# A change to a kernel

A Trainium2 kernel in raw Bass. Each change is traced through the code before it is run; then its result is given, and at the end why.

## The inputs

From the reference program:

~~~python
D_MODEL = 1024
BATCH = 1
SEQ = 128
DEPTH = 2
DEC_BATCH = 1
DEC_SEQ = 256
PAST_LEN = 128
GRID_W = 64
N_MIXERS = 2
N_CONV_LAYERS = (DEPTH + 1) // 2
N_DN_LAYERS = DEPTH // 2
D_FF = 2816
CONV_WIDTH = 31
DN_HEADS = 8
DN_DK = 128
DN_DV = 128
DN_QK = DN_HEADS * DN_DK
DN_VD = DN_HEADS * DN_DV
DN_PROJ = 2 * DN_QK + 2 * DN_VD + 4 * DN_HEADS
DN_SHORT_CONV = 3
DN_CHUNK = 64
N_MOD = 9
DEEPNORM_ALPHA = (2.0 * DEPTH) ** 0.25
DEEPNORM_BETA = (8.0 * DEPTH) ** -0.25
LN_EPS = 1e-5
kernel_name = "hybrid_conv_deltanet_flow_step"
_drawn_inputs = setup_inputs
def setup_inputs(seed: int = 0) -> dict:
    key = jax.random.key(seed)
    ks = jax.random.split(key, 32)
    f32 = jnp.float32
    nrm = lambda i, shape, s: jax.random.normal(ks[i], shape, f32) * s
    d = D_MODEL
    dt = jnp.exp(jax.random.uniform(ks[24], (N_DN_LAYERS, 2, DN_HEADS), f32, np.log(1e-3), np.log(1e-1)))
    return {
        "x_prompt": nrm(0, (BATCH, SEQ, d), 1.0),
        "x_sample": nrm(1, (DEC_BATCH, DEC_SEQ, d), 1.0),
        "state_delta": nrm(2, (DEC_BATCH, N_DN_LAYERS, 2, DN_HEADS, DN_DK, DN_DV), 0.3),
        "c": nrm(3, (DEC_BATCH, d), 1.0),
        "c_ctx": nrm(4, (d,), 1.0),
        "w_mod": nrm(5, (DEPTH, d, N_MOD * d), 0.5 * d ** -0.5),
        "b_mod": nrm(6, (DEPTH, N_MOD * d), 0.02),
        "ln_g": 1.0 + nrm(7, (DEPTH, 3, d), 0.02),
        "ln_b": nrm(8, (DEPTH, 3, d), 0.02),
        "ffn_w_in": nrm(9, (DEPTH, 2, d, 2 * D_FF), d ** -0.5),
        "ffn_w_out": nrm(10, (DEPTH, 2, D_FF, d), DEEPNORM_BETA * D_FF ** -0.5),
        "cv_w1": nrm(11, (N_CONV_LAYERS, d, 2 * d), d ** -0.5),
        "cv_b1": nrm(12, (N_CONV_LAYERS, 2 * d), 0.02),
        "cv_dw": nrm(13, (N_CONV_LAYERS, CONV_WIDTH, d), CONV_WIDTH ** -0.5),
        "cv_dwb": nrm(14, (N_CONV_LAYERS, d), 0.02),
        "cv_ln_g": 1.0 + nrm(15, (N_CONV_LAYERS, d), 0.02),
        "cv_ln_b": nrm(16, (N_CONV_LAYERS, d), 0.02),
        "cv_w2": nrm(17, (N_CONV_LAYERS, d, d), DEEPNORM_BETA * d ** -0.5),
        "cv_b2": nrm(18, (N_CONV_LAYERS, d), 0.02),
        "dn_w_in": nrm(19, (N_DN_LAYERS, d, DN_PROJ), d ** -0.5),
        "dn_conv": nrm(20, (N_DN_LAYERS, DN_SHORT_CONV, 2 * DN_QK + DN_VD), DN_SHORT_CONV ** -0.5),
        "dn_a_log": jnp.log(jax.random.uniform(ks[21], (N_DN_LAYERS, 2, DN_HEADS), f32, 1.0, 16.0)),
        "dn_dt_bias": jnp.log(jnp.expm1(dt)),
        "dn_norm_g": 1.0 + nrm(22, (N_DN_LAYERS, DN_DV), 0.02),
        "dn_w_out": nrm(23, (N_DN_LAYERS, DN_VD, d), DEEPNORM_BETA * DN_VD ** -0.5),
    }
def setup_inputs(seed=0):
    import zlib
    import numpy as np
    out = dict(_drawn_inputs(seed))
    spreads = {}
    factors = {'cv_b1': 8.0,
     'cv_dwb': 8.0,
     'cv_ln_g': 31.196,
     'cv_ln_b': 30.938,
     'cv_b2': 8.0,
     'dn_norm_g': 58.929}
    for name, (base, spread) in spreads.items():
        noise = np.random.default_rng([zlib.crc32(name.encode()), seed]).standard_normal(out[name].shape)
        drawn = base * np.exp(spread * noise) if base else spread * noise
        out[name] = __import__('jax').numpy.asarray(drawn.astype(out[name].dtype))
    for name, factor in factors.items():
        out[name] = (out[name] * factor).astype(out[name].dtype)
    return out
~~~

## The kernel

This version passes the check below. Parts that the changes do not touch are left out, as marked.

~~~python
import numpy as np
import concourse.bass as bass
from concourse import mybir
F32 = mybir.dt.float32
F32R = mybir.dt.float32r
ACT = mybir.ActivationFunctionType
ALU = mybir.AluOpType
ds = bass.ds
P = 128
D = 1024
KC = D // P
DEPTH = 2
DFF = 2816
FC = DFF // P
TP, TS = 128, 256
T = TP + TS
NT = T // P
GW = 64
TAPS = 31
H = 8
ALPHA = (2.0 * DEPTH) ** 0.25
LN_EPS = 1e-5
GROUPS = ((0, 0, TP), (1, TP, T))
RING = 4
DN_BLOCKS = 32
UNITS = (2 * FC + 3 * KC, 2 * KC + KC, 2 * FC + 3 * KC, 2 * FC + 3 * KC, DN_BLOCKS + KC, 2 * FC + 3 * KC)
UNIT0 = tuple(sum(UNITS[:s]) for s in range(6))
FFN_THIRDS = ((0, 8), (8, 15), (15, 22))
COL_BMOD = (0, P)
COL_LNG, COL_LNB = 72, P + 72
COL_DW = 2 * P
COL_C = 3 * P + 120
COL_DNCONV = 4 * P
COL_B1, COL_DWB, COL_CLNG, COL_CLNB, COL_B2, COL_CCTX = (4 * P + n for n in (72, 88, 96, 104, 112, 120))
MOD_FIRST = 2
MOD_BESIDE_IN = {0: 3, 2: 1}
MOD_IN_NORM = {0: 2, 1: 2, 2: 2, 3: 1, 4: 1}
MOD_BESIDE_GLU = 2
MOD_IN_CONV_NORM = 2
MOD_COLS = 32
MW = D // 4
BASE_LEVEL = 4
BASE = 1 << BASE_LEVEL
SYSTEMS = 2 * NT * H
def program(nc, x_prompt, x_sample, state_delta, c, c_ctx, w_mod, b_mod, ln_g, ln_b, ffn_w_in, ffn_w_out,
# ... lines 46 to 50 left out
    with ctx:
        def sb(name, shape, dt=F32, where=ctx):
            return where.enter_context(nc.sbuf_tensor(name, shape, dt))
        def sem(name):
            return ctx.enter_context(nc.semaphore(name))
        x = sb("x", [P, KC, T])
        r = sb("r", [P, KC, T])
        h_hi = sb("h_hi", [P, KC, T], F32R)
        h_lo = sb("h_lo", [P, KC, T], F32R)
        h_full = sb("h_full", [P, 4, T])
# ... lines 61 to 65 left out
        h_scale = sb("h_scale", [P, KC, 2])
        h_shift = sb("h_shift", [P, KC, 2])
# ... lines 68 to 99 left out
        with ExitStack() as region:
            HALF = TAPS // 2
            GR = TS // GW
# ... lines 103 to 155 left out
        SCAN = ((0, 1, 2), (0, 2, 1))
        LEVELS = 7
        UPPER = LEVELS - BASE_LEVEL
# ... lines 159 to 171 left out
        update = o_all[0:SYSTEMS].rearrange("m a t -> m (a t)")[:, P * BASE:P * BASE + (P // BASE) * (BASE // 2) ** 2]
        def every_other(ap, n, side):
            if len(ap.shape) == 2:
                return ap.rearrange("p (a s c) -> p a s c", s=2, c=1 << n)[:, :, side]
            return ap.rearrange("p t (a s c) -> p t a s c", s=2, c=1 << n)[:, :, :, side]
        bank = [ctx.enter_context(nc.psum_tensor(f"bank{n}", [P, 512], F32)) for n in range(8)]
# ... lines 178 to 180 left out
        def systems_ps(ps):
            return ps[:, 0:T].rearrange("p (t h c) -> p t h c", t=NT, h=H)
        def u_bank(k, d):
            return bank[2 + d] if k != 1 else bank[d]
# ... lines 185 to 206 left out
        r_scaled = sem("r_scaled")
# ... lines 208 to 217 left out
        folded = sem("folded")
        x_ready = sem("x_ready")
        h_ready = sem("h_ready")
        h_hi_ready = sem("h_hi_ready")
        h_lo_ready = sem("h_lo_ready")
# ... lines 223 to 279 left out
        x_set = sem("x_set")
# ... lines 281 to 314 left out
        def norm_of(s):
            return s + (s > 0)
        PE_CHUNK = KC // 2 - 1
        V_TAPS = [(o, tap) for o in range(KC) if o != PE_CHUNK for tap in range(TAPS)]
        V_BESIDE_GLU = 18
        ROW_TAPS = [(o, tap) for o in range(PE_CHUNK) for tap in range(TAPS)]
        ROW_BESIDE_GLU = 8
        def v_taps_done(o):
            return (TAPS + 1) * (o + 1 - (o > PE_CHUNK)) + (2 * GR - 1) * max(0, o + 1 - KC // 2)
        squares_at = [square[:, n] for n in range(4)] + [h_full[:, n] for n in range(4)]
        ADDS = ((0, 1), (2, 3), (0, 2))
        DN_CONSTS = 18 + 6 * UPPER
        SUM_ORDER = [*range(H, 2 * H), *range(H)]
        SQUARES_AT_V = {0: range(0, 4), 1: range(4, 8), 2: range(8, 12), 4: range(12, 16)}
        SOLVE_STEPS = 2 * (BASE - 2) + 1
        GATE_A_BETA = 5
        LAST_UNIT = UNIT0[stages - 1] + UNITS[stages - 1]
        def mod_col(s):
            return 72 * (s // 3) + 24 * (s % 3)
        def ffn_of(s):
            return ffn_w_in[s // 3, (s % 3) // 2], ffn_w_out[s // 3, (s % 3) // 2]
# ... lines 336 to 353 left out
        BEFORE_NORM = 4
        TABLES = (3, 4, 0, 1, 2)
        def early_raw(n):
            return mod_raw[:, n] if n < 4 else mod_early[:, n - 4]
        def in_slices(q):
            return (range(0, 2), *(range(n, n + 1) for n in range(2, KC)), range(0))[q]
        @block.sync
        def _(sp):
            def load_unit(u, slot, src, chunks=8, first=False):
                if not first:
                    sp.wait_ge(w_hi_ready, u - RING + 1)
                    sp.wait_ge(w_lo_ready, u - RING + 1)
                sp.dma_start(w_raw[:, slot, 0:chunks], src).then_inc(w_in[slot], 16)
            def load_mod(g0, i, k):
                sp.wait_ge(mod_used, KC * i + (KC * g0 + k - 3))
                src = w_mod[g0 // 9, k * P:(k + 1) * P, ds(i * D + g0 % 9 * D, D)]
                sp.dma_start(mod_raw[:, k % 4], src).then_inc(mod_in[k % 4], 16)
            def ffn_in_units(s, pair, eighth=0, beside=None, first=False, which=range(4)):
                wv = ffn_of(s)[0].rearrange("(k p) m -> p k m", p=P)
                for j in range(4):
                    col = (j % 2) * DFF + (j // 2) * P
                    if j in which:
                        load_unit(UNIT0[s] + 4 * pair + j, j, wv[:, :, ds(pair * (2 * P) + col, P)], first=first)
                    if beside is not None:
                        for k in {3: (0, 1), 4: (2,), 5: (3,), 6: (4,), 7: (5, 6, 7)}.get(eighth + j, ()):
                            load_mod(mod_in_chunk[s], beside, k)
            def load_norm_slices(groups, part):
                if part == 0:
                    for g in groups[:1]:
                        for k in range(BEFORE_NORM, KC):
                            load_mod(g, 0, k)
                for g in groups[1:]:
                    for k in range(4 * part, 4 * part + 4):
                        load_mod(g, 0, k)
            def load_glu_slice(m):
                load_mod(mod_glu[0], m // KC, m % KC)
            def load_early(g, slices):
                for k in slices:
                    n = KC * g + k
                    src = w_mod[0, k * P:(k + 1) * P, g * D:(g + 1) * D]
                    sp.dma_start(early_raw(n), src).then_inc(mod_early_in[n], 16)
# ... lines 395 to 430 left out
                    def load_first(n):
                        col = n // 4 * (2 * P) + (n % 2) * D + (n % 4 // 2) * P
                        load_unit(u0 + n, n % RING, wv[:, :, col:col + P])
                    def load_second(n):
                        load_unit(u0 + 2 * KC + n, n % RING, wv2[:, :, n * P:(n + 1) * P])
# ... lines 436 to 497 left out
        def _(pool):
            pool.memset(ident[:, :], 0.0).then_inc(consts, 1)
            pool.wait_ge(consts, 1)
            pool.memset(mean_w[:, :], 1.0 / D).then_inc(consts, 1)
            pool.wait_ge(consts, 2)
            pool.memset(eps[:, :], LN_EPS).then_inc(consts, 1)
            pool.wait_ge(consts, 3)
            pool.memset(table[96:P, 0:2, :], 0.0).then_inc(consts, 1)
            pool.wait_ge(consts, 4)
            pool.memset(cond[:, :, :], 0.0).then_inc(consts, 1)
            pool.wait_ge(consts, 5)
            pool.memset(r_sum[:, :], 0.0).then_inc(r_summed, 1)
            pool.wait_ge(r_summed, 1)
            pool.affine_select(out=ident[:, :], in_=ident[:, :], compare_op=ALU.not_equal, fill=1.0, base=0,
                               pattern=[[-1, P]], channel_multiplier=1).then_inc(consts, 1)
            def lower_h(k):
                for o in range(KC):
                    pool.wait_ge(h_hi_ready, KC * k + o + 1)
                    pool.tensor_tensor(h_lo[:, o], h_full[:, o % 4], h_hi[:, o].bitcast(F32), ALU.subtract).then_inc(h_lo_ready, 1)
            def sum_squares(norm):
                for j, (a, b) in enumerate(ADDS):
                    if j < 2:
                        pool.wait_ge(squared, KC * norm + 2 * j + 2)
                    else:
                        pool.wait_ge(sum_g, 3 * norm + 2)
                    pool.tensor_tensor(squares_at[a], squares_at[a], squares_at[b], ALU.add).then_inc(sum_g, 1)
            def conv_on_pool():
                for o in range(PE_CHUNK):
                    out = conv[:, o, TP:T].rearrange("p (g w) -> p g w", w=GW)
                    for tap in range(1, TAPS):
                        n = (TAPS - 1) * o + tap - 1
                        pool.wait_ge(row_tap, n + o + 2)
                        if n:
                            pool.wait_ge(tap_g, n)
                        pool.tensor_tensor(out, out, row_prod[:, n % 4], ALU.add).then_inc(tap_g, 1)
                sum_squares(1)
                for o in range(KC):
                    pool.wait_ge(conv_hi, o + 1)
                    pool.tensor_tensor(h_lo[:, o], conv_full[:, o % 4], h_hi[:, o].bitcast(F32), ALU.subtract).then_inc(conv_lo, 1)
            def delta_on_pool():
                done = [0]
                def each(instruction):
                    done[0] += 1
                    instruction.then_inc(dn_consts, 1)
                    pool.wait_ge(dn_consts, done[0])
# ... lines 543 to 579 left out
                with pool.Fori(0, H) as h:
                    pool.wait_ge(norm_spread, h + 1)
                    for form, m in enumerate((inv, inv_t)):
                        for d in range(2):
                            whole = [P, NT, P // BASE, BASE]
                            last = pool.tensor_tensor(m[:, d].rearrange("p t (b c) -> p t b c", c=BASE),
                                                      base_inv[:, form, d, :, ds(h, 1), :].to_broadcast(whole),
                                                      blocks[:, :].rearrange("p (b c) -> p b c", c=BASE).unsqueeze(1).to_broadcast(whole), ALU.mult)
                    last.then_inc(inv_begun, 1)
                    pool.wait_ge(inv_begun, h + 1)
                    for d in range(2):
                        for t in range(NT):
                            last = pool.tensor_tensor(v_beta[:, d, t:t + 1], v_tok[:, t, ds(h, 1)],
                                                      beta[:, t, ds(h + d * H, 1)].unsqueeze(2).to_broadcast([P, 1, P]), ALU.mult)
                    last.then_inc(v_beta_ready, 1)
                    pool.wait_ge(v_beta_ready, h + 1)
                for o in range(KC):
                    pool.wait_ge(o_hi, o + 1)
                    pool.tensor_tensor(h_lo[:, o], h_full[:, o % 4], h_hi[:, o].bitcast(F32), ALU.subtract).then_inc(o_lo, 1)
                pool.wait_ge(o_gated, 2 * H)
            lower_h(0)
            for s in range(stages):
                if s == 1:
                    pool.wait_ge(mean_ready, s)
                    pool.memset(glu_seq[:, :, :], 0.0).then_inc(pads_ready, 1)
                    pool.wait_ge(pads_ready, 1)
                    pool.memset(glu_row[:, :, :, :], 0.0).then_inc(pads_ready, 1)
                    pool.wait_ge(pads_ready, 2)
                if s:
                    pool.wait_ge(mean_ready, s)
                    pool.memset(r_sum[:, :], 0.0).then_inc(r_summed, 1)
                if s == 4:
                    delta_on_pool()
                pool.wait_ge(x_ready, KC * (s + 1))
                pool.tensor_scalar(r[:, :, :], x[:, :, :], ALPHA, 0.0, ALU.mult, ALU.add).then_inc(r_scaled, 1)
                if s == 1:
                    conv_on_pool()
                for o in range(KC - 1):
                    pool.wait_ge(r_ready, KC * s + o + 2)
                    pool.wait_ge(r_summed, KC * s + o + 1)
                    pool.tensor_tensor(r_sum[:, :], r_sum[:, :], r[:, o], ALU.add).then_inc(r_summed, 1)
                sum_squares(norm_of(s))
                if s + 1 < stages:
                    lower_h(s + 1)
        @block.scalar
        def _(act):
            def upper_w(u, slot, lap):
                if not (isinstance(u, int) and u < RING):
                    act.wait_ge(unit_used, u - RING + 1)
                act.wait_ge(w_in[slot], lap * 16)
                act.activation(w_hi[:, slot], w_raw[:, slot], ACT.Copy).then_inc(w_hi_ready, 1)
            def upper_h(k, o):
                act.wait_ge(h_ready, KC * k + o + 1)
                act.activation(h_hi[:, o], h_full[:, o % 4], ACT.Copy).then_inc(h_hi_ready, 1)
            def squares(norm, src):
                for o in range(KC):
                    act.wait_ge(centred, KC * norm + o + 1)
                    act.activation(squares_at[o], src[:, o], ACT.Square).then_inc(squared, 1)
                act.wait_ge(var_added, norm + 1)
                act.activation(rstd[:, :], var_ps[:, 0:T], ACT.Sqrt, bias=eps[:, :]).then_inc(dev_ready, 1)
            def delta_on_scalar(u0):
                with act.Fori(0, 2 * H // 4) as i:
                    for j in range(4):
                        upper_w(u0 + 4 * i + j + RING, j, i + (u0 // RING + 2))
                        act.wait_ge(lin_step, 20 * i + 5 * (j + 1))
                        act.activation(qk[:, ds(4 * i + j, 1)], lin[:, j % 2].unsqueeze(1), ACT.Silu).then_inc(silu_done, 1)
                act.wait_ge(dn_small_in, 64)
                act.activation(w_ab_hi[:, :, :], w_ab[:, :, :], ACT.Copy).then_inc(w_ab_ready, 1)
                def store_v(b):
                    act.wait_ge(v_turned, b + 1)
                    act.activation(v_tok[:, :, b], bank[6 + b % 2][:, 0:T].rearrange("p (t c) -> p t c", c=P),
                                   ACT.Copy).then_inc(v_stored, 1)
                for b in range(H):
# ... lines 653 to 664 left out
                    if b == 3:
# ... lines 666 to 668 left out
                        act.wait_ge(gate_a, 2)
                        act.activation(soft[:, :, :], soft[:, :, :], ACT.Exp, scale=-1.0).then_inc(gate_a, 1)
                        act.wait_ge(gate_a, 3)
                        act.activation(soft[:, :, :], soft[:, :, :], ACT.Ln, bias=1.0).then_inc(gate_a, 1)
                        act.activation(beta[:, :, :], ab[:, :, 2 * H:4 * H], ACT.Sigmoid).then_inc(gate_a, 1)
                    if b == 5:
                        act.wait_ge(dn_consts, DN_CONSTS)
                        act.wait_ge(qk_summed, 2 * H)
                        act.activation(qk_norm[:, :], bank[4][0:2 * H, 0:T], ACT.Sqrt, scale=q_scale[:, 0:1], bias=q_scale[:, 1:2]).then_inc(qk_norm_ready, 1)
                def store_solved(form, half):
                    ps = bank[4 + 2 * form + half][:, 0:T].rearrange("p (c d t h) -> p d t h c", d=2, t=NT, h=H)
                    for d in range(2):
                        act.activation(base_inv[:, (form + d) % 2, d, :, :, half * (BASE // 2):(half + 1) * (BASE // 2)], ps[:, d], ACT.Copy).then_inc(base_ready, 1)
                for j in range(H):
# ... lines 683 to 688 left out
                    if j == 1:
                        act.wait_ge(base_diff, 2)
                        act.activation(base_exp, base_exp, ACT.Relu, scale=-1.0).then_inc(base_decay, 1)
                        act.wait_ge(base_decay, 1)
                        act.activation(base_exp, base_exp, ACT.Exp, scale=-1.0).then_inc(base_decay, 1)
                        act.wait_ge(gate_v, 11)
                        act.activation(end_decay[:, :, :], end_decay[:, :, :], ACT.Exp).then_inc(gate_a, 1)
# ... lines 696 to 746 left out
                act.wait_ge(o_summed, H)
                act.activation(qk_norm[0:H, :], bank[4][0:H, 0:T], ACT.Sqrt, scale=1.0 / P, bias=eps[0:H, :]).then_inc(o_norm_ready, 1)
                for o in range(KC):
                    act.wait_ge(o_gated, H + o + 1)
                    act.activation(h_hi[:, o], h_full[:, o % 4], ACT.Copy).then_inc(o_hi, 1)
                for o in range(KC):
                    u = u0 + DN_BLOCKS + o + RING
# ... lines 754 to 759 left out
                    4: ((c_ctx.rearrange("(r p) -> r p", p=P), 120, 128), (dn_conv[0].rearrange("t (r p) -> (t r) p", p=P), 0, 72),
                        (cv_b1[0].rearrange("(r p) -> r p", p=P), 72, 88), (cv_dwb[0].rearrange("(r p) -> r p", p=P), 88, 96),
                        (cv_ln_g[0].rearrange("(r p) -> r p", p=P), 96, 104), (cv_ln_b[0].rearrange("(r p) -> r p", p=P), 104, 112),
                        (cv_b2[0].rearrange("(r p) -> r p", p=P), 112, 120))}
            for t in TABLES:
                if t == 0:
                    act.wait_ge(consts, 4)
                for src, a, b in rows[t]:
                    act.dma_start(table[a:b, t, :], src).then_inc(table_in[t], 16)
            act.wait_ge(table_out, 2)
            act.activation(cond[:, :, 0], params[:, COL_CCTX:COL_CCTX + KC], ACT.Silu).then_inc(cond_ready, 1)
            act.activation(cond[:, :, 1], params[:, COL_C:COL_C + KC], ACT.Silu).then_inc(cond_ready, 1)
            for j in range(2):
                upper_w(j, j, 1)
            for o in range(KC):
                upper_h(0, o)
            for j in range(2, RING):
                upper_w(j, j, 1)
            for s in range(stages):
                u0 = UNIT0[s]
                if is_ffn[s]:
                    f0 = FC * ffns[s]
                    with act.Fori(0, FC // 2) as i:
                        for q in range(2):
                            act.wait_ge(unit_used, u0 + 4 * i + 2 * q + 2)
                            act.activation(silu_g[:, q], bank[2 + q][:, 0:T], ACT.Silu).then_inc(silu_ready, 1)
                            act.wait_ge(act_ready, f0 + 2 * i + q + 2)
                            act.activation(act_hi[:, ds(2 * i + q, 1)], act_full[:, ds(q, 1)], ACT.Copy).then_inc(act_hi_ready, 1)
                            for j in range(2):
                                upper_w(u0 + 4 * i + 2 * q + j + RING, 2 * q + j, i + (u0 // RING + 2))
                    if s == stages - 1:
# ... lines 791 to 797 left out
                elif s == 1:
                    def row_product(o, tap):
                        n = (TAPS - 1) * o + tap - 1
                        src = glu_row[:, o, :, tap:tap + GW]
                        w = params[:, COL_DW + tap * KC + o:COL_DW + tap * KC + o + 1]
                        if tap == 0:
                            act.wait_ge(glu_ready, o + 2)
                            act.activation(conv[:, o, TP:T].rearrange("p (g w) -> p g w", w=GW), src, ACT.Identity, scale=w,
                                           bias=params[:, COL_DWB + o:COL_DWB + o + 1]).then_inc(row_tap, 1)
                        else:
                            if n > 3:
                                act.wait_ge(tap_g, n - 3)
                            act.activation(row_prod[:, n % 4], src, ACT.Copy, scale=w).then_inc(row_tap, 1)
                    for o in range(KC):
                        act.wait_ge(unit_used, u0 + 2 * o + 2)
                        act.activation(sigm[:, o % 2], bank[2 + o % 2][:, 0:T], ACT.Sigmoid,
                                       bias=params[:, COL_B1 + KC + o:COL_B1 + KC + o + 1]).then_inc(sigm_ready, 1)
                        for j in range(ROW_BESIDE_GLU):
                            row_product(*ROW_TAPS[ROW_BESIDE_GLU * o + j])
# ... lines 817 to 820 left out
                    for tap in range(TAPS):
                        if tap >= 4:
                            act.wait_ge(diag_used, tap - 3)
                        act.activation(diag[:, tap % 4], ident[:, :], ACT.Copy,
                                       scale=params[:, COL_DW + tap * KC + PE_CHUNK:COL_DW + tap * KC + PE_CHUNK + 1]).then_inc(diag_ready, 1)
                        for j in range(len(left) * tap // TAPS, len(left) * (tap + 1) // TAPS):
                            row_product(*left[j])
                    act.wait_ge(diag_used, TAPS)
                    for ps, a, b in ((bank[2], 0, TP), (bank[3], TP, T)):
                        act.activation(conv[:, PE_CHUNK, a:b], ps[:, 0:b - a], ACT.Identity,
                                       bias=params[:, COL_DWB + PE_CHUNK:COL_DWB + PE_CHUNK + 1]).then_inc(tap_p, 1)
                    squares(1, conv)
                    for o in range(KC):
# ... lines 834 to 836 left out
                        act.activation(conv_full[:, o % 4], conv[:, o], ACT.Silu, scale=params[:, COL_CLNG + o:COL_CLNG + o + 1],
                                       bias=params[:, COL_CLNB + o:COL_CLNB + o + 1]).then_inc(conv_act, 1)
                        act.wait_ge(conv_act, o + 1)
                        act.activation(h_hi[:, o], conv_full[:, o % 4], ACT.Copy).then_inc(conv_hi, 1)
                    for o in range(KC):
                        u = u0 + 2 * KC + o
                        act.wait_ge(unit_used, u + 1)
                        if o >= 2:
                            act.wait_ge(r_ready, KC * s + o)
                        act.activation(y_biased[:, o % 2], bank[o % 2][:, 0:T], ACT.Identity,
                                       bias=params[:, COL_B2 + o:COL_B2 + o + 1]).then_inc(y_ready, 1)
                        if u + RING < LAST_UNIT:
                            upper_w(u + RING, o % RING, (u + RING) // RING + 1)
                elif s == 4:
                    delta_on_scalar(u0)
                squares(norm_of(s), r)
                for o in range(KC):
                    act.wait_ge(normed, KC * s + o + 1)
                    n = (s // 3 * 3 + s % 3) * KC + o
                    act.activation(x[:, o], r[:, o], ACT.Identity, scale=params[:, COL_LNG + n:COL_LNG + n + 1],
                                   bias=params[:, COL_LNB + n:COL_LNB + n + 1]).then_inc(x_ready, 1)
                    if s + 1 < stages:
                        upper_h(s + 1, o)
        @block.vector
        def _(dve):
            def lower_w(u, slot):
                dve.wait_ge(w_hi_ready, u + 1)
                dve.tensor_tensor(w_lo[:, slot], w_raw[:, slot], w_hi[:, slot].bitcast(F32), ALU.subtract).then_inc(w_lo_ready, 1)
            def copy_mod(g0, i, half=0):
                dve.wait_ge(mod_used, KC * i + KC * (g0 + 1))
                dve.tensor_copy(mod_rows[half], mod_ps[half]).then_inc(mod_copied, 1)
            def store_mod(g0, i, half=0):
                dve.wait_ge(mod_turned, i + g0 + 1)
                pairs = lambda ap: ap.rearrange("p (j e) c -> p j e c", e=2)
                src = mod_turned_ps[half].rearrange("p (e j c) -> p j e c", e=2, j=4)[:, :, :, 0:2]
                bias = params[:, ds(KC * i + (COL_BMOD[g0 // 9] + g0 % 9 * KC), KC)].unsqueeze(2).to_broadcast([P, KC, 2])
                dve.tensor_tensor(pairs(mod[:, ds(KC * i + KC * g0, KC), :]), src, pairs(bias), ALU.add).then_inc(mod_ready, 1)
            def copy_groups(groups):
                dve.wait_ge(mod_used, KC * (groups[-1] + 1))
                for g in groups:
                    copy_mod(g, 0, half_of[g])
            def store_groups(groups):
                if groups:
                    dve.wait_ge(mod_turned, groups[-1] + 1)
                for g in groups:
                    store_mod(g, 0, half_of[g])
            def scale_of(k):
                dve.wait_ge(mod_ready, 3 * k + 2)
                dve.tensor_scalar(scale1[:, :, :], mod[:, mod_col(k) + KC:mod_col(k) + 2 * KC, :], 1.0, None,
                                  ALU.add).then_inc(small, 1)
            def fold(s):
                scale_of(s + 1)
                dve.wait_ge(small, 2 * s + 3)
                of_norm = lambda col: params[:, col + s * KC:col + (s + 1) * KC].unsqueeze(2).to_broadcast([P, KC, 2])
                dve.tensor_tensor(h_scale[:, :, :], scale1[:, :, :], of_norm(COL_LNG), ALU.mult).then_inc(folded, 1)
                dve.tensor_tensor(h_shift[:, :, :], scale1[:, :, :], of_norm(COL_LNB), ALU.mult).then_inc(folded, 1)
                dve.wait_ge(folded, 3 * s + 2)
                dve.tensor_tensor(h_shift[:, :, :], h_shift[:, :, :], mod[:, mod_col(s + 1):mod_col(s + 1) + KC, :], ALU.add).then_inc(folded, 1)
            def modulate(k, o, src, scale, shift):
                if KC * k + o >= 4:
                    dve.wait_ge(h_lo_ready, KC * k + o - 3)
                for g, a, b in GROUPS:
                    last = dve.tensor_scalar(h_full[:, o % 4, a:b], src[:, o, a:b], scale[:, o, g:g + 1],
                                             shift[:, o, g:g + 1], ALU.mult, ALU.add)
                last.then_inc(h_ready, 1)
            def deviation(norm, src, mean_there, count, meanwhile=None):
                dve.wait_ge(mean_there, count)
                for o in range(KC):
                    dve.tensor_tensor(src[:, o], src[:, o], mean_ps[:, 0:T], ALU.subtract).then_inc(centred, 1)
                for j, (a, b) in enumerate(ADDS):
                    if j < 2:
# ... lines 908 to 916 left out
            def conv_on_vector(u0):
# ... lines 918 to 920 left out
                def glu(o):
                    dve.wait_ge(sigm_ready, o + 1)
                    bias = params[:, COL_B1 + o:COL_B1 + o + 1]
                    dve.scalar_tensor_tensor(glu_seq[:, o, HALF:HALF + TP], bank[o % 2][:, 0:TP], bias, sigm[:, o % 2, 0:TP],
                                             ALU.add, ALU.mult)
                    if o < KC // 2:
                        g3 = lambda ap: ap.rearrange("p (g w) -> p g w", w=GW)
                        dve.scalar_tensor_tensor(glu_row[:, o, :, HALF:HALF + GW], g3(bank[o % 2][:, TP:T]), bias,
                                                 g3(sigm[:, o % 2, TP:T]), ALU.add, ALU.mult).then_inc(glu_ready, 1)
                    else:
                        dve.scalar_tensor_tensor(glu_col[:, o - KC // 2], bank[o % 2][:, TP:T], bias, sigm[:, o % 2, TP:T],
                                                 ALU.add, ALU.mult).then_inc(glu_ready, 1)
                def add_tap(chain, o, out, src, tap):
                    nonlocal taps
                    w = params[:, COL_DW + tap * KC + o:COL_DW + tap * KC + o + 1]
                    dwb = params[:, COL_DWB + o:COL_DWB + o + 1]
                    if (chain, o) not in last:
                        scalars = (w, None, ALU.mult) if chain == "odd" else (w, dwb, ALU.mult, ALU.add)
                        dve.tensor_scalar(out, src, *scalars).then_inc(tap_v, 1)
                    else:
                        dve.wait_ge(tap_v, last[chain, o])
                        dve.scalar_tensor_tensor(out, src, w, out, ALU.mult, ALU.add).then_inc(tap_v, 1)
                    taps += 1
                    last[chain, o] = taps
# ... lines 945 to 979 left out
            def delta_on_vector(u0):
                def short_conv(first, j, out, ps):
                    w = [params[:, ds(first + (COL_DNCONV + tap * 3 * H + j), 1)] for tap in range(3)]
                    n = 5 * first + 5 * j
                    dve.tensor_scalar(out, ps[:, 0:T], w[1], None, ALU.mult).then_inc(lin_step, 1)
                    dve.wait_ge(lin_step, n + 1)
                    for _, a, b in GROUPS:
                        dve.scalar_tensor_tensor(out[:, a + 1:b], ps[:, a:b - 1], w[0], out[:, a + 1:b], ALU.mult, ALU.add).then_inc(lin_step, 1)
                    for g, a, b in GROUPS:
                        dve.wait_ge(lin_step, n + 2 + g)
                        dve.scalar_tensor_tensor(out[:, a:b - 1], ps[:, a + 1:b], w[2], out[:, a:b - 1], ALU.mult, ALU.add).then_inc(lin_step, 1)
                    dve.wait_ge(lin_step, n + 5)
# ... lines 992 to 999 left out
                def select(h, ahead):
                    one = lambda rows, n: (ident[0:rows, ahead:ahead + n * H].rearrange("p (n c) -> p n c", c=H)[:, :, ds(h, 1)]
                                           .to_broadcast([rows, n, P]))
                    dve.tensor_copy(sel_qk[:, :, :], one(2 * H, 2))
                    dve.tensor_copy(sel_row[:, :, :], one(4 * H, 4)).then_inc(sel_ready, 1)
                def fold_gram(b):
                    masked = gram_masked[b % 2][:, :].rearrange("p (t q) -> p t q", t=NT)
                    dve.wait_ge(gram_ready, b + 1)
                    dve.tensor_tensor(masked, bank[2 + b % 2][:, 0:T].rearrange("p (t q) -> p t q", t=NT),
                                      blocks[:, :].unsqueeze(1).to_broadcast([P, NT, P]), ALU.mult).then_inc(gram_masked_ready, 1)
                    dve.wait_ge(gram_masked_ready, b + 1)
                    dve.tensor_reduce(gram[:, :, b, :], masked.rearrange("p t (b c) -> p t c b", c=BASE), mybir.AxisListType.X, ALU.add).then_inc(gram_folded, 1)
                def to_systems(ap):
                    return ap.unsqueeze(3).to_broadcast([P, NT, H, BASE])
                def of_direction(ap, d):
                    return ap[:, :, d * H:(d + 1) * H]
                def by_column(ap):
                    return ap.unsqueeze(1).unsqueeze(1).to_broadcast([P, NT, H, BASE])
                for b in range(H):
# ... lines 1019 to 1023 left out
                    if b == 0:
                        dve.wait_ge(w_ab_ready, 1)
                        dve.tensor_tensor(w_ab_lo[:, :, :], w_ab[:, :, :], w_ab_hi[:, :, :].bitcast(F32), ALU.subtract).then_inc(w_ab_ready, 1)
                        select(0, 0)
                        dve.wait_ge(dn_consts, DN_CONSTS)
# ... lines 1029 to 1032 left out
                        dve.wait_ge(fold_step, 3)
                        dve.tensor_scalar(strict[:, :], strict[:, :], 1.0, None, ALU.subtract).then_inc(fold_step, 1)
                        dve.wait_ge(fold_step, 4)
                    if b == 1:
# ... lines 1037 to 1074 left out
                def solve_base(first, end):
                    for j in range(first, end):
                        shape = [SYSTEMS, P // BASE, BASE - 1 - j, j]
                        product = update[:, 0:(P // BASE) * (BASE - 1 - j) * j].rearrange("m (b i c) -> m b i c", b=P // BASE, c=j)
                        below = solved_blocks[:, :, j + 1:BASE, 0:j]
                        if j > 1:
                            dve.wait_ge(solve_step, 2 * j - 2)
                        dve.tensor_tensor(product, solved_blocks[:, :, j + 1:BASE, j:j + 1].to_broadcast(shape),
                                          solved_blocks[:, :, j:j + 1, 0:j].to_broadcast(shape), ALU.mult).then_inc(solve_step, 1)
                        dve.wait_ge(solve_step, 2 * j - 1)
                        dve.tensor_tensor(below, below, product, ALU.add).then_inc(solve_step, 1)
                for j in range(H):
# ... lines 1087 to 1122 left out
                    if j == 6:
                        dve.wait_ge(gate_t, 2)
                        dve.tensor_copy(rows_hi[:, :], bank[2][0:4 * H, 0:T]).then_inc(gate_v, 1)
                        dve.wait_ge(gate_v, 12)
                        dve.tensor_tensor(rows_lo[:, :], bank[2][0:4 * H, 0:T], rows_hi[:, :].bitcast(F32), ALU.subtract).then_inc(gate_v, 1)
                dve.wait_ge(gate_a, 8)
                dve.scalar_tensor_tensor(minus_beta_g[:, :, :], beta[:, :, :], -1.0, g_decay[:, :, :], ALU.mult, ALU.mult).then_inc(gate_v, 1)
                dve.wait_ge(gate_v, 14)
                tiles = lambda ap: ap[:, 0:T].rearrange("p (t c) -> p t c", c=P)
                with dve.Fori(0, H) as h:
# ... lines 1133 to 1136 left out
                    for d in range(2):
                        for t in range(NT):
                            last = dve.scalar_tensor_tensor(qk_decay[:, d, t], bank[2 + d][:, t * P:(t + 1) * P], g_col[:, t, ds(h + d * H, 1)],
                                                            never[:, d], ALU.subtract, ALU.add)
                        last.then_inc(diff_ready, 1)
                    dve.wait_ge(kk_ready, h + 1)
                    for d in range(2):
# ... lines 1144 to 1154 left out
                    for n in range(BASE_LEVEL, LEVELS):
# ... lines 1156 to 1162 left out
                        if m == 0:
                            dve.wait_ge(k_turned, h + 1)
                            for d in range(2):
                                for k in range(2):
                                    t = SCAN[d][k]
                                    last = dve.tensor_scalar(k_decay[:, d, k], bank[6][:, t * P:(t + 1) * P], end_decay[:, t, ds(h + d * H, 1)],
                                                             None, ALU.mult)
                            last.then_inc(k_decay_ready, 1)
                        if m == 1:
                            select(h, 1)
# ... lines 1173 to 1191 left out
                for h in range(H):
                    dve.wait_ge(o_spread, h + 1)
                    if h >= 4:
                        dve.wait_ge(o_lo, h - 3)
                    dve.tensor_tensor(h_full[:, h % 4], o_all[:, h], bank[h % 2][:, 0:T], ALU.mult).then_inc(o_gated, 1)
            for n, started in enumerate((act_ready, r_ready, glu_ready)):
                dve.memset(begun[:, n:n + 1], 0.0).then_inc(started, 1)
# ... lines 1199 to 1217 left out
            for s in range(stages):
                u0 = UNIT0[s]
                if is_ffn[s]:
                    f0 = FC * ffns[s]
                    def in_pair(pair, beside=None, taken=()):
                        for q in range(2):
# ... lines 1224 to 1230 left out
                            dve.tensor_tensor(act_lo[:, ds(2 * pair + q, 1)], act_full[:, ds(q, 1)],
                                              act_hi[:, ds(2 * pair + q, 1)].bitcast(F32), ALU.subtract).then_inc(act_lo_ready, 1)
                            for j in range(2):
                                lower_w(u0 + 4 * pair + 2 * q + j + RING, 2 * q + j)
# ... lines 1235 to 1259 left out
                def add_gated(done, count, o, ps):
                    dve.wait_ge(done, count)
                    for g, a, b in GROUPS:
                        last = dve.scalar_tensor_tensor(r[:, ds(o, 1), a:b], ps[:, a:b].unsqueeze(1), gate[:, ds(o, 1), g:g + 1],
                                                        r[:, ds(o, 1), a:b], ALU.mult, ALU.add)
                    last.then_inc(r_ready, 1)
                if is_ffn[s]:
                    v0 = u0 + 2 * FC
                    def out_body(i, units):
                        for q in range(12):
                            if q % 3 == 2:
                                add_gated(unit_used, v0 + 12 * i + q + 1, 4 * i + q // 3, bank[(q // 3) % 2])
                            if q < units:
                                lower_w(v0 + 12 * i + q + RING, q % RING)
# ... lines 1274 to 1283 left out
                    for o in range(KC):
                        add_gated(unit_used, u0 + DN_BLOCKS + o + 1, o, bank[2 + o % 2])
                        if o < KC - 1 and u0 + DN_BLOCKS + o + RING < LAST_UNIT:
                            lower_w(u0 + DN_BLOCKS + o + RING, o % RING)
                more = s + 1 < stages
                def meanwhile():
                    fold(s)
                    lower_w(u0 + UNITS[s] - 1 + RING, (u0 + UNITS[s] - 1) % RING)
                deviation(norm_of(s), r, mean_ready, s + 1, meanwhile if more else None)
                if more:
                    dve.wait_ge(folded, 3 * s + 3)
                def normalise(o):
                    dve.tensor_tensor(r[:, o], r[:, o], rstd[:, :], ALU.mult).then_inc(normed, 1)
                normalise(0)
                for o in range(KC):
                    if 0 < o < KC - 1:
                        normalise(o + 1)
                    if more:
                        dve.wait_ge(normed, KC * s + o + 1)
                        modulate(s + 1, o, r, h_scale, h_shift)
                    if o == 0:
                        normalise(1)
            for n in range(2 * NT):
                half, t = n // NT, n % NT
                dve.wait_ge(turned, 5 + KC + n + 1)
                dve.tensor_copy(x_rows[:, t, 512 * half:512 * half + 512], bank[n % 4][:, :]).then_inc(rows_ready, 1)
        @block.tensor
        def _(pe):
            def split_product(ps, w_slot, k, a_hi, a_lo, start, stop):
                pe.matmul(ps, w_hi[:, w_slot, k], a_hi, start=start, stop=False)
                pe.matmul(ps, w_hi[:, w_slot, k], a_lo, start=False, stop=False)
                return pe.matmul(ps, w_lo[:, w_slot, k], a_hi, start=False, stop=stop)
            def unit(u, slot, ps, hi, lo, chunks, first=True, last=True):
                pe.wait_ge(w_lo_ready, u + 1)
                for n, k in enumerate(chunks):
                    mm = split_product(ps, slot, n, hi[:, k], lo[:, k], first and n == 0, last and n == len(chunks) - 1)
                mm.then_inc(unit_used, 1)
            def units_of_input(u, slots, ready, count, beside=()):
                pe.wait_ge(w_lo_ready, u + 2)
                for k in range(KC):
                    pe.wait_ge(ready, count + k + 1)
                    for slot, ps in slots:
                        mm = split_product(ps[:, 0:T], slot, k, h_hi[:, k], h_lo[:, k], k == 0, k == KC - 1)
                        if k == KC - 1:
                            mm.then_inc(unit_used, 1)
                    for g in beside:
                        mod_slice(g, 0, k)
            def keep_warm(n):
                for _ in range(n):
                    pe.matmul(bank[7][:, 0:P], mean_w[:, :], ident[:, :], start=True, stop=True)
# ... lines 1334 to 1367 left out
            def early_slice(g, k):
                if g and k == 0:
                    pe.wait_ge(mod_copied, g)
                pe.wait_ge(mod_early_in[KC * g + k], 16)
                for j in range(4):
                    mm = pe.matmul(mod_ps[0][MOD_COLS * j:MOD_COLS * (j + 1), :], cond[:, k, :],
                                   early_raw(KC * g + k)[:, MW * j:MW * (j + 1)], start=(k == 0), stop=(k == KC - 1))
                mm.then_inc(mod_used, 1)
            def turn_mod(g0, i, stored=0):
                if not (isinstance(i, int) and g0 + i == 0):
                    pe.wait_ge(mod_ready, i + g0 - stored)
                pe.wait_ge(mod_copied, i + g0 + 1)
                half = half_of[g0 + i] if isinstance(i, int) else 0
                for e in range(2):
                    mm = pe.transpose(mod_turned_ps[half][:, e * P:(e + 1) * P], mod_rows[half][:, e * P:(e + 1) * P], ident[:, :])
                mm.then_inc(mod_turned, 1)
            def turn_groups(groups):
                for n, g in enumerate(groups):
                    turn_mod(g, 0, n)
# ... lines 1387 to 1394 left out
                def turn_v(b):
                    pe.wait_ge(silu_done, 2 * H + b + 1)
                    if b >= 2:
                        pe.wait_ge(v_stored, b - 1)
                    if b == 1:
                        pe.wait_ge(mod_ready, mod_norm_chunk[3][-1] + 1)
                    for t in range(NT):
                        mm = pe.transpose(bank[6 + b % 2][:, t * P:(t + 1) * P], v_silu[:, b % 2, t * P:(t + 1) * P], ident[:, :])
                    mm.then_inc(v_turned, 1)
                def sum_squares_of(m):
                    b = SUM_ORDER[m]
                    pe.wait_ge(qk_squared, m + 1)
                    pe.matmul(bank[4][0:2 * H, 0:T], one_hot[:, 2 * H - 1 - b:4 * H - 1 - b], squares_at[m % 8],
                              start=(m == 0), stop=(m == 2 * H - 1)).then_inc(qk_summed, 1)
# ... lines 1409 to 1491 left out
                def spread(ps, sel, hi, lo):
                    pe.matmul(ps[:, 0:T], sel, hi, start=True, stop=False)
                    return pe.matmul(ps[:, 0:T], sel, lo, start=False, stop=True)
                def spread_norms():
                    spread(bank[0], sel_qk[:, 1], qk_rnorm_hi[:, :], qk_rnorm_lo[:, :])
                    spread(bank[1], sel_qk[:, 0], qk_rnorm_hi[:, :], qk_rnorm_lo[:, :]).then_inc(norm_spread, 1)
                def spread_rows():
                    for n in range(4):
                        mm = spread(bank[2 + n], sel_row[:, n], rows_hi[:, :], rows_lo[:, :])
                        if n % 2:
                            mm.then_inc(rows_spread, 1)
# ... lines 1503 to 1549 left out
                    def solve(k, ready, count):
                        for d in range(2):
                            pe.wait_ge(ready, count + d)
                            pe.matmul(u_bank(k, d)[:, 0:P], inv_t[:, d, SCAN[d][k]], v_beta[:, d, SCAN[d][k]],
                                      start=True, stop=True).then_inc(u_ready, 1)
# ... lines 1555 to 1724 left out
_INS = ['x_prompt', 'x_sample', 'state_delta', 'c', 'c_ctx', 'w_mod', 'b_mod', 'ln_g', 'ln_b', 'ffn_w_in', 'ffn_w_out',
        'cv_w1', 'cv_b1', 'cv_dw', 'cv_dwb', 'cv_ln_g', 'cv_ln_b', 'cv_w2', 'cv_b2',
        'dn_w_in', 'dn_conv', 'dn_a_log', 'dn_dt_bias', 'dn_norm_g', 'dn_w_out']
_OUTS = [(1, TP, D), (1, TS, D), (1, 1, 2, H, P, P)]
def kernel(**inputs):
# ... lines 1730 to 1733 left out
    for name in _INS:
        a = np.ascontiguousarray(inputs[name])
        arrays["in_" + name] = a
        args.append(nc.dram_tensor("in_" + name, a.shape, mybir.dt.from_np(a.dtype), kind="ExternalInput").ap())
    for i, shape in enumerate(_OUTS):
        args.append(nc.dram_tensor(f"out_{i}", shape, F32, kind="ExternalOutput").ap())
# ... lines 1740 to 1743 left out
~~~

## The check

Each version is built for the chip and then run in the instruction-level simulator with its race detector on. The run must end, and the outputs must be finite and agree with the reference within bounds. A version can fail by a data race, a semaphore race, a deadlock, NaN or inf, wrong values, a read of memory that it has not written, or a refusal by the build. The simulator fills memory that was never written with NaN and refuses most reads of bytes that still belong to an earlier tile.

## Change 1, to the kernel above

~~~diff
--- before.py
+++ after.py
@@ -510,9 +510,9 @@
             pool.wait_ge(r_summed, 1)
             pool.affine_select(out=ident[:, :], in_=ident[:, :], compare_op=ALU.not_equal, fill=1.0, base=0,
                                pattern=[[-1, P]], channel_multiplier=1).then_inc(consts, 1)
-            def lower_h(k):
+            def lower_first():
                 for o in range(KC):
-                    pool.wait_ge(h_hi_ready, KC * k + o + 1)
+                    pool.wait_ge(h_hi_ready, o + 1)
                     pool.tensor_tensor(h_lo[:, o], h_full[:, o % 4], h_hi[:, o].bitcast(F32), ALU.subtract).then_inc(h_lo_ready, 1)
             def sum_squares(norm):
                 for j, (a, b) in enumerate(ADDS):
@@ -597,7 +597,7 @@
                     pool.wait_ge(o_hi, o + 1)
                     pool.tensor_tensor(h_lo[:, o], h_full[:, o % 4], h_hi[:, o].bitcast(F32), ALU.subtract).then_inc(o_lo, 1)
                 pool.wait_ge(o_gated, 2 * H)
-            lower_h(0)
+            lower_first()
             for s in range(stages):
                 if s == 1:
                     pool.wait_ge(mean_ready, s)
@@ -619,8 +619,6 @@
                     pool.wait_ge(r_summed, KC * s + o + 1)
                     pool.tensor_tensor(r_sum[:, :], r_sum[:, :], r[:, o], ALU.add).then_inc(r_summed, 1)
                 sum_squares(norm_of(s))
-                if s + 1 < stages:
-                    lower_h(s + 1)
         @block.scalar
         def _(act):
             def upper_w(u, slot, lap):
@@ -628,9 +626,13 @@
                     act.wait_ge(unit_used, u - RING + 1)
                 act.wait_ge(w_in[slot], lap * 16)
                 act.activation(w_hi[:, slot], w_raw[:, slot], ACT.Copy).then_inc(w_hi_ready, 1)
-            def upper_h(k, o):
-                act.wait_ge(h_ready, KC * k + o + 1)
+            def upper_first(o):
+                act.wait_ge(h_ready, o + 1)
                 act.activation(h_hi[:, o], h_full[:, o % 4], ACT.Copy).then_inc(h_hi_ready, 1)
+            def upper_h(o):
+                for g, a, b in GROUPS:
+                    last = act.activation(h_hi[:, o, a:b], r[:, o, a:b], ACT.Identity, scale=h_scale[:, o, g:g + 1], bias=h_shift[:, o, g:g + 1])
+                last.then_inc(h_hi_ready, 1)
             def squares(norm, src):
                 for o in range(KC):
                     act.wait_ge(centred, KC * norm + o + 1)
@@ -772,7 +774,7 @@
             for j in range(2):
                 upper_w(j, j, 1)
             for o in range(KC):
-                upper_h(0, o)
+                upper_first(o)
             for j in range(2, RING):
                 upper_w(j, j, 1)
             for s in range(stages):
@@ -852,11 +854,12 @@
                 squares(norm_of(s), r)
                 for o in range(KC):
                     act.wait_ge(normed, KC * s + o + 1)
+                    if s + 1 < stages:
+                        act.wait_ge(folded, 3 * s + 3)
+                        upper_h(o)
                     n = (s // 3 * 3 + s % 3) * KC + o
                     act.activation(x[:, o], r[:, o], ACT.Identity, scale=params[:, COL_LNG + n:COL_LNG + n + 1],
                                    bias=params[:, COL_LNB + n:COL_LNB + n + 1]).then_inc(x_ready, 1)
-                    if s + 1 < stages:
-                        upper_h(s + 1, o)
         @block.vector
         def _(dve):
             def lower_w(u, slot):
@@ -1296,13 +1299,15 @@
                     dve.tensor_tensor(r[:, o], r[:, o], rstd[:, :], ALU.mult).then_inc(normed, 1)
                 normalise(0)
                 for o in range(KC):
-                    if 0 < o < KC - 1:
-                        normalise(o + 1)
                     if more:
                         dve.wait_ge(normed, KC * s + o + 1)
                         modulate(s + 1, o, r, h_scale, h_shift)
-                    if o == 0:
-                        normalise(1)
+                    if o < KC - 1:
+                        normalise(o + 1)
+                    if more:
+                        dve.wait_ge(h_ready, KC * (s + 1) + o + 1)
+                        dve.wait_ge(h_hi_ready, KC * (s + 1) + o + 1)
+                        dve.tensor_tensor(h_lo[:, o], h_full[:, o % 4], h_hi[:, o].bitcast(F32), ALU.subtract).then_inc(h_lo_ready, 1)
             for n in range(2 * NT):
                 half, t = n // NT, n % NT
                 dve.wait_ge(turned, 5 + KC + n + 1)
~~~

### Trace

**Step 1. The diff in order.**
- Pool: `lower_h(k)` becomes `lower_first()`, which waits `h_hi_ready` 1..8 and increments `h_lo_ready` 1..8. The buffers are `h_full`, `h_hi`, `h_lo`.
- Pool, before the stage loop: the call is renamed.
- Pool, end of each stage: `lower_h(s + 1)` is removed, with its eight waits on `h_hi_ready`.
- Scalar: `upper_h(k, o)` becomes `upper_first(o)` for stage 0. A new `upper_h(o)` reads `r`, `h_scale`, `h_shift` and writes `h_hi[:, o]` in two column groups, 0:128 and 128:384.
- Scalar, start-up: the call is renamed.
- Scalar, stage end: after `normed`, it adds a wait on `folded` for 3s+3, calls `upper_h(o)`, then writes `x[:, o]`.
- Vector, stage end: the order becomes modulate, normalise the next chunk, then the new `h_lo` subtraction behind `h_ready` and `h_hi_ready`.

**Step 2. Stage 0 start.** `lower_first` waits o+1 on `h_hi_ready`, equal to the old KC·0+o+1. `upper_first` waits o+1 on `h_ready`, likewise. The first eight increments of each semaphore are as before.

**Step 3. Can the new loop deadlock?** Take s=0, o=0. Vector issues `normalise(0)` (`normed`=1), then `wait_ge(normed, 1)` and modulate, which waits `h_lo_ready` KC·1+0-3 = 5. `lower_first` took that to 8. Then comes `normalise(1)` (`normed`=2), and waits on `h_ready` 9 and `h_hi_ready` 9. Scalar needs `normed` 1 and `folded` 3. Vector itself waits for `folded` 3s+3 ahead of the loop, so that holds. Scalar issues `upper_h(0)` and `h_hi_ready` reaches 9. Subtraction 0 takes `h_lo_ready` to 9.

Middle trip, o=4: modulate waits KC+1 = 9, which subtraction 0 gave. Last trip, o=7: modulate waits 12, given by subtraction 3, and no further normalise is issued. Scalar needs `normed` 8, issued in trip 6 before Vector's wait on `h_hi_ready` 15. No cycle shows. In the last stage `more` is false, so only normalise 0..7 run and `normed` still gains eight.

**Step 4. Are the operands legal?** `upper_h` takes `h_scale[:, o, g:g + 1]` and `h_shift[:, o, g:g + 1]`, each [128, 1] in SBUF. The ScalarE page of the Trainium skill lets scale and bias be per-partition pointers. `r` is F32 and `h_hi` is F32R, as in the previous Copy activation. The subtraction has two SBUF inputs starting at partition 0, so the same quadrant.

**Step 5. Does the value change?** ScalarE does one fused multiply-add and Vector a multiply and an add. `h_hi` may therefore differ from the rounding of `h_full` by a tiny amount. `h_lo` is `h_full` minus the actual `h_hi`, so the sum is still `h_full` up to the rounding of `h_lo`. No wrong value comes from this.

**Step 6. `h_hi` written early?** It no longer waits for `h_ready`. Its earlier readers are PE matmuls of stage s. `normed` follows `deviation`, whose first line waits `mean_there` at s+1, an increment PE makes at the end of a stage's work. PE matmuls complete in program order. The code issuing `mean_ready` is left out, but the printed use places it after the stage's `r` is complete. No fault is established here.

**Step 7. `h_full` reuse.** Scalar no longer reads it after stage 0. Modulate o writes slot o%4 after `h_lo_ready` KC·k+o-3, meaning subtraction o-4 is finished. As squares storage, slots 0..3 are written again only after a later `centred`, behind matmuls that need the `h_lo` of this stage. This closes.

**Step 8. `h_lo_ready` has two incrementers.** Pool gives 1..8, Vector the rest. Vector's first subtraction, in stage 1's input, comes after stage 0's `mean_ready`, so after matmuls that used Pool's `h_lo`. No mixing is seen.

**Step 9. `h_scale` and `h_shift` rewritten by the next `fold`.** Scalar is a new reader. Vector waits for `h_hi_ready` of all eight chunks before it reaches the next `fold`, and the increment is on the second activation of an in-order engine. Ordered.

**Step 10. The removed block: what else did Pool's waits hold?** After `sum_squares(norm_of(s))`, Pool used to wait for `h_hi_ready` up to KC·(s+1)+8. That came from Scalar after `h_ready` of the same count, hence after all of Vector's modulates had read `r`.

Now Pool goes to the next trip, s'=1 for s=0. It waits `mean_ready` 1, does the pad memsets, and memsets `r_sum`. Then `pool.wait_ge(x_ready, KC * (s + 1))`, which is 16, and `pool.tensor_scalar(r[:, :, :], x[:, :, :], ALPHA, ...)`, which overwrites all of `r`.

What does `x_ready` = 16 imply? Scalar's `x[:, 7]` activation, which waited `normed` 8 and `folded` 3. Vector's `normed` 8 is `normalise(7)`, issued in trip o=6. Vector's `modulate(1, 7, r, h_scale, h_shift)` comes afterwards in trip o=7, behind subtraction 6.

**Step 11. Is there another edge from that modulate to Pool's write?** The modulate increments `h_ready` to 16. Its waiters are Vector itself and `upper_first` (up to 8 only). Pool's printed path from `sum_squares(0)` to the write waits on `mean_ready`, `pads_ready` and `x_ready`. Scalar's path to `x_ready` 16 waits on `normed` and `folded` only. None of these follows modulate 7.

So Pool's write of `r[:, 7]` and Vector's read of `r[:, 7]` are unordered. In time they are also close: Scalar does three activations after `normed` 8, while Vector must wait for `h_hi_ready` 15, subtract chunk 6, then modulate 7. The engines are independent and only semaphores order them, by the Trainium skill's architecture overview ("The Big Picture").

**Step 12. Other stages.** The same gap recurs at s'=2, 3 and 5. At s'=4, `delta_on_pool` runs first and waits for work that needs `h_lo`, which closes it there. Scalar's own reads of `r` in `upper_h` precede the `x` activation on one queue, so they are covered.

**Step 13. Weighing.** No cycle, illegal operand or numeric fault precedes the gap. Removing Pool's `h_hi_ready` waits leaves the ALPHA scaling of `r` unordered with the last modulate's read of `r`, first between stages 0 and 1. The semaphores lack that edge on every schedule, so the forecast is a data race on `r`.

Verdict before the run: it fails with a data race (chance of passing: 6 in 100).

### Result

The version failed with a data race.

~~~text
RaceCondition: Single-core race (core 0)
WRITE(r) without proper synchronization with prior op READ(r) which is DVE instruction #222, but this WRITE is only synchronized with DVE instructions through #220.
Prior Instruction I-4267 : DVE TensorScalarPtr wait:S[h_lo_ready]>=12 out=[dt.float32@h_full_set+1152:[[1536, 128], [1, 128]]] in=[dt.float32@r_set+2688:[[3072, 128], [1, 128]], dt.float32@h_scale_set+14:[[16, 128], [1, 1]], dt.float32@h_shift_set+14:[[16, 128], [1, 1]]] op0=AluOpType.mult reverse0=False op1=AluOpType.add reverse1=False apply_transpose=False is_tensor_scalar_addr=False is_scalar_tensor_tensor=False is_tensor_tensor_scan=False negate_second_output=False 
Current Instruction I-1487 :  PL TensorScalarPtr wait:S[x_ready]>=16 out=[dt.float32@r_set:[[3072, 128], [1, 3072]]] in=[dt.float32@x_set:[[3072, 128], [1, 3072]], 1.4142135623730951, 0] op0=AluOpType.mult reverse0=False op1=AluOpType.add reverse1=False apply_transpose=False is_tensor_scalar_addr=False is_scalar_tensor_tensor=False is_tensor_tensor_scan=False negate_second_output=False  update:S[r_scaled]++1
~~~

## Trying a fix

Steps 10 and 11 found this. The message's prior read, DVE #222 at `r_set+2688`, is chunk 7's modulate, group 0; Pool's ALPHA write has `x_ready` 16, reaching only DVE #220. Pool needs a wait counting past the last modulate, where its removed waits stood.

~~~diff
--- before.py
+++ after.py
@@ -620,4 +620,6 @@
                     pool.tensor_tensor(r_sum[:, :], r_sum[:, :], r[:, o], ALU.add).then_inc(r_summed, 1)
                 sum_squares(norm_of(s))
+                if s + 1 < stages:
+                    pool.wait_ge(h_lo_ready, KC * (s + 2))
         @block.scalar
         def _(act):
~~~

After stage 0 Pool waits for `h_lo_ready` 16, which Vector's last subtraction gives, behind both groups of modulate 7. Every stage boundary gets the same edge. Vector's loop needs only Scalar's `h_hi_ready` there and Pool's sums are already issued, so no cycle appears. Later increments come from Vector in order, so the count is safe. The remaining risk is a second race, hidden by the first, in left-out lines or from Scalar's dropped `h_ready` waits. Chance of passing: 90 in 100.

The patched version passed the check.

The run confirms the cause, but no chip ran it. It cures the fault, with more order than needed: Pool also awaits subtraction 7, and its next `r_sum` and pad memsets, which do not touch `r`, are held behind it as well. "Vector's loop needs only Scalar's `h_hi_ready` there" is false at s=0: `dve.wait_ge(h_lo_ready, KC * k + o - 3)` waits for Pool's earlier increments 5 to 8, already given. No hidden second race showed.

## Why change 1 failed

The rule is in the Trainium skill's architecture overview: engines run in parallel, ordered only by semaphores, and unsynchronised access to the same memory is a real hazard. Before the change, the deleted `lower_h(s + 1)` protected these lines: its last `h_hi_ready` wait was raised only behind all of Vector's modulates. A chip could thus modulate already overwritten values; how often the timing allows it is not run.

The trace in hindsight. The forecast was right. Step 10 decided it by listing the waits that left with `lower_h(s + 1)`, and step 11 confirmed that no other printed wait reaches modulate 7.

Two side claims of step 7 are wrong. It says that Scalar no longer reads `h_full` after stage 0, but in stage 4 Scalar issues `act.activation(h_hi[:, o], h_full[:, o % 4], ACT.Copy).then_inc(o_hi, 1)`. It also says the `h_full` slots take squares again "only after a later `centred`", but in stage 4 `sum_squares_of` reads `squares_at[m % 8]`, so those slots also take squares before that stage's `centred`. Step 6 is too narrow where it names only PE matmuls as the earlier readers of `h_hi`: the `h_lo` subtractions on Pool and Vector read it too. The forecast rests on none of these. Recounted: `h_lo_ready` waits 5, 9 and 12, `h_hi_ready` 15 in trip 6, and three Scalar activations after `normed` 8 all hold.

Step 6 rested on the left-out increment of `mean_ready`, and step 12's stage 4 on the partly left-out `delta_on_pool`. The patched version passed with only Pool's `h_lo_ready` wait added, so for the simulator the doubts in steps 3, 5, 6, 7, 8 and 9 close for that version. It does not test step 12's claim on stage 4, because the new wait comes ahead of `delta_on_pool`.

To carry over. When work moves from one engine to another, list the waits that leave with it, and check whether a later access of the old engine to a shared buffer, or of an engine that waits on it, relied on them. Before a write to a buffer in SBUF, the remaining order must reach the last reads of those bytes as well as their last write; before a read there, it must reach the last write.
